# Packing the split low-rank gate weight into one 32-column stationary operand and folding its halves in the gate-up product

A Trainium2 kernel in Tile, reviewed for correctness before it was run.

## The reference

~~~python
import jax, jax.numpy as jnp
from jax import lax
import numpy as np
D_MODEL = 2048
BATCH = 1
SEQ = 256
DEPTH = 1
MEM_LEN = 256
EPS = 1e-6
GLA_HEADS = 4
GLA_DK = D_MODEL // (4 * GLA_HEADS)
GLA_DV = D_MODEL // (2 * GLA_HEADS)
GLA_GATE_RANK = 16
GLA_TAU = 16.0
GLA_CHUNK = 64
SG_GROUPS = 4
SG_DIM = D_MODEL // (2 * SG_GROUPS)
SG_CHUNK = 128
XA_HEADS = 4
XA_DIM = D_MODEL // (2 * XA_HEADS)
BRANCH_W = D_MODEL // 2
N_BRANCH = 3
D_FF = 256 * ((8 * D_MODEL // 3 + 255) // 256)
IN_SPLITS = (GLA_HEADS * GLA_DK,
             GLA_HEADS * GLA_DK,
             GLA_HEADS * GLA_DV,
             GLA_HEADS * GLA_DV,
             GLA_GATE_RANK,
             SG_GROUPS * SG_DIM,
             SG_GROUPS * SG_DIM,
             XA_HEADS * XA_DIM,
             N_BRANCH * D_MODEL)
IN_WIDTH = 12304
kernel_name = "hybrid_gla_gmlp_memxattn_macaron"
def rmsnorm(x, g):
    xf = x.astype(jnp.float32)
    y = xf * lax.rsqrt(jnp.mean(xf * xf, axis=-1, keepdims=True) + EPS)
    return (y * g.astype(jnp.float32)).astype(x.dtype)
def swiglu(h, w_gate, w_up, w_down):
    return (jax.nn.silu(h @ w_gate) * (h @ w_up)) @ w_down
def gla(q, k, v, log_a, r, out_norm):
    B, S, H, dk = q.shape
    dv = v.shape[-1]
    C = GLA_CHUNK
    n = S // C
    def to_chunks(t):
        return t.astype(jnp.float32).reshape(B, n, C, H, t.shape[-1]).transpose(1, 0, 3, 2, 4)
    qc = to_chunks(q) * (dk ** -0.5)
    kc, vc, gc = to_chunks(k), to_chunks(v), to_chunks(log_a)
    mask = jnp.tril(jnp.ones((C, C), dtype=bool))[:, :, None]
    def step(state, inp):
        qb, kb, vb, gb = inp
        b = jnp.cumsum(gb, axis=2)
        inter = jnp.einsum('bhtd,bhde->bhte', qb * jnp.exp(b), state)
        diff = b[:, :, :, None, :] - b[:, :, None, :, :]
        decay = jnp.exp(jnp.where(mask, diff, -jnp.inf))
        scores = jnp.einsum('bhtd,bhsd,bhtsd->bhts', qb, kb, decay)
        intra = jnp.einsum('bhts,bhse->bhte', scores, vb)
        b_last = b[:, :, -1:, :]
        new_state = (jnp.exp(b_last[:, :, 0, :])[..., None] * state
                     + jnp.einsum('bhsd,bhse->bhde', kb * jnp.exp(b_last - b), vb))
        return new_state, inter + intra
    s0 = jnp.zeros((B, H, dk, dv), jnp.float32)
    _, o = lax.scan(step, s0, (qc, kc, vc, gc))
    o = o.transpose(1, 0, 3, 2, 4).reshape(B, S, H, dv)
    o = o * lax.rsqrt(jnp.mean(o * o, axis=-1, keepdims=True) + EPS) * out_norm.astype(jnp.float32)
    o = o * jax.nn.silu(r.astype(jnp.float32))
    return o.reshape(B, S, H * dv).astype(v.dtype)
def spatial_gating(u_pre, v_pre, ln_g, ln_b, w_s, b_s):
    B, S, _ = u_pre.shape
    G, c, T = SG_GROUPS, SG_DIM, SG_CHUNK
    u = jax.nn.gelu(u_pre, approximate=False).reshape(B, S, G, c)
    v = jax.nn.gelu(v_pre, approximate=False).reshape(B, S, G, c).astype(jnp.float32)
    mu = jnp.mean(v, axis=-1, keepdims=True)
    var = jnp.mean((v - mu) ** 2, axis=-1, keepdims=True)
    v = (v - mu) * lax.rsqrt(var + EPS) * ln_g.astype(jnp.float32) + ln_b.astype(jnp.float32)
    v = v.reshape(B, S // T, T, G, c)
    w = w_s.astype(jnp.float32) * jnp.tril(jnp.ones((T, T), jnp.float32))
    v = jnp.einsum('gts,bnsgc->bntgc', w, v) + b_s.astype(jnp.float32).T[:, :, None]
    out = u.astype(jnp.float32) * v.reshape(B, S, G, c)
    return out.reshape(B, S, G * c).astype(u_pre.dtype)
def memory_attention(q, mem_n, w_kv_mem):
    B, S, H, dh = q.shape
    M = mem_n.shape[1]
    kv = mem_n @ w_kv_mem
    k, v = jnp.split(kv, 2, axis=-1)
    k = k.reshape(B, M, H, dh)
    v = v.reshape(B, M, H, dh)
    s = jnp.einsum('bshd,bmhd->bhsm', q, k).astype(jnp.float32) * (dh ** -0.5)
    p = jax.nn.softmax(s, axis=-1).astype(v.dtype)
    o = jnp.einsum('bhsm,bmhd->bshd', p, v)
    return o.reshape(B, S, H * dh)
def mixer(h, mem_n, w_in, gla_w_gate_up, gla_gate_bias, gla_out_norm,
          sg_ln_g, sg_ln_b, sg_w_s, sg_b_s, w_kv_mem, w_branch, w_out):
    B, S, D = h.shape
    offsets = []
    acc = 0
    for width in IN_SPLITS[:-1]:
        acc += width
        offsets.append(acc)
    proj = h @ w_in
    q, k, v, r, g_lr, su, sv, xq, gate_pre = jnp.split(proj, offsets, axis=-1)
    log_a = jax.nn.log_sigmoid((g_lr @ gla_w_gate_up + gla_gate_bias).astype(jnp.float32)) / GLA_TAU
    y_gla = gla(q.reshape(B, S, GLA_HEADS, GLA_DK), k.reshape(B, S, GLA_HEADS, GLA_DK),
                v.reshape(B, S, GLA_HEADS, GLA_DV), log_a.reshape(B, S, GLA_HEADS, GLA_DK),
                r.reshape(B, S, GLA_HEADS, GLA_DV), gla_out_norm)
    y_sg = spatial_gating(su, sv, sg_ln_g, sg_ln_b, sg_w_s, sg_b_s)
    y_xa = memory_attention(xq.reshape(B, S, XA_HEADS, XA_DIM), mem_n, w_kv_mem)
    gates = jax.nn.sigmoid(gate_pre.astype(jnp.float32)).reshape(B, S, N_BRANCH, D)
    merged = jnp.zeros((B, S, D), jnp.float32)
    for i, y in enumerate((y_gla, y_sg, y_xa)):
        merged = merged + gates[:, :, i, :] * (y @ w_branch[i]).astype(jnp.float32)
    return merged.astype(h.dtype) @ w_out
def setup_inputs(seed: int = 0) -> dict:
    key = jax.random.key(seed)
    ks = jax.random.split(key, 24)
    f32 = jnp.float32
    L, D = DEPTH, D_MODEL
    def nrm(k, shape, scale):
        return jax.random.normal(k, shape, f32) * scale
    def gain(k, shape):
        return 1.0 + 0.01 * jax.random.normal(k, shape, f32)
    return {
        "x": jax.random.normal(ks[0], (BATCH, SEQ, D), f32),
        "mem": jax.random.normal(ks[1], (BATCH, MEM_LEN, D), f32),
        "ffn1_norm": gain(ks[2], (L, D)),
        "ffn1_w_gate": nrm(ks[3], (L, D, D_FF), D ** -0.5),
        "ffn1_w_up": nrm(ks[4], (L, D, D_FF), D ** -0.5),
        "ffn1_w_down": nrm(ks[5], (L, D_FF, D), D_FF ** -0.5),
        "mix_norm": gain(ks[6], (L, D)),
        "mem_norm": gain(ks[7], (L, D)),
        "w_in": nrm(ks[8], (L, D, IN_WIDTH), D ** -0.5),
        "gla_w_gate_up": nrm(ks[9], (L, GLA_GATE_RANK, GLA_HEADS * GLA_DK), GLA_GATE_RANK ** -0.5),
        "gla_gate_bias": nrm(ks[10], (L, GLA_HEADS * GLA_DK), 0.01),
        "gla_out_norm": gain(ks[11], (L, GLA_HEADS, GLA_DV)),
        "sg_ln_g": gain(ks[12], (L, SG_GROUPS, SG_DIM)),
        "sg_ln_b": nrm(ks[13], (L, SG_GROUPS, SG_DIM), 0.01),
        "sg_w_s": nrm(ks[14], (L, SG_GROUPS, SG_CHUNK, SG_CHUNK), SG_CHUNK ** -0.5),
        "sg_b_s": gain(ks[15], (L, SG_GROUPS, SG_CHUNK)),
        "w_kv_mem": nrm(ks[16], (L, D, 2 * XA_HEADS * XA_DIM), D ** -0.5),
        "w_branch": nrm(ks[17], (L, N_BRANCH, BRANCH_W, D), BRANCH_W ** -0.5),
        "w_out": nrm(ks[18], (L, D, D), D ** -0.5),
        "ffn2_norm": gain(ks[19], (L, D)),
        "ffn2_w_gate": nrm(ks[20], (L, D, D_FF), D ** -0.5),
        "ffn2_w_up": nrm(ks[21], (L, D, D_FF), D ** -0.5),
        "ffn2_w_down": nrm(ks[22], (L, D_FF, D), D_FF ** -0.5),
        "final_norm": gain(ks[23], (D,)),
    }
def reference(x, mem, ffn1_norm, ffn1_w_gate, ffn1_w_up, ffn1_w_down, mix_norm, mem_norm,
              w_in, gla_w_gate_up, gla_gate_bias, gla_out_norm, sg_ln_g, sg_ln_b, sg_w_s, sg_b_s,
              w_kv_mem, w_branch, w_out, ffn2_norm, ffn2_w_gate, ffn2_w_up, ffn2_w_down, final_norm):
    for l in range(DEPTH):
        x = x + 0.5 * swiglu(rmsnorm(x, ffn1_norm[l]), ffn1_w_gate[l], ffn1_w_up[l], ffn1_w_down[l])
        h = rmsnorm(x, mix_norm[l])
        mem_n = rmsnorm(mem, mem_norm[l])
        x = x + mixer(h, mem_n, w_in[l], gla_w_gate_up[l], gla_gate_bias[l], gla_out_norm[l],
                      sg_ln_g[l], sg_ln_b[l], sg_w_s[l], sg_b_s[l], w_kv_mem[l], w_branch[l], w_out[l])
        x = x + 0.5 * swiglu(rmsnorm(x, ffn2_norm[l]), ffn2_w_gate[l], ffn2_w_up[l], ffn2_w_down[l])
    return rmsnorm(x, final_norm)
_first_inputs = setup_inputs
def setup_inputs(seed=0):
    import zlib
    import numpy as np
    out = dict(_first_inputs(seed))
    spreads = {}
    factors = {'ffn1_norm': 8.0,
     'mix_norm': 7.219,
     'mem_norm': 56.654,
     'gla_gate_bias': 64.0,
     'gla_out_norm': 64.0,
     'sg_ln_g': 64.0,
     'sg_ln_b': 64.0,
     'sg_b_s': 64.0,
     'ffn2_norm': 64.0,
     'final_norm': 33.163}
    for name, (base, spread) in spreads.items():
        noise = np.random.default_rng([zlib.crc32(name.encode()), seed]).standard_normal(out[name].shape)
        drawn = base * np.exp(spread * noise) if base else spread * noise
        out[name] = __import__('jax').numpy.asarray(drawn.astype(out[name].dtype))
    for name, factor in factors.items():
        out[name] = (out[name] * factor).astype(out[name].dtype)
    return out
_narrow_inputs = setup_inputs
def setup_inputs(seed=0):
    out = dict(_narrow_inputs(seed))
    wider = {'mem_norm': 3.43,
     'gla_out_norm': 7.28,
     'sg_ln_g': 10.82,
     'sg_ln_b': 10.07,
     'sg_b_s': 7.73,
     'ffn2_norm': 4.76,
     'final_norm': 6.46}
    for name, times in wider.items():
        mean = out[name].mean()
        out[name] = (mean + times * (out[name] - mean)).astype(out[name].dtype)
    return out
_drawn_inputs = setup_inputs
def setup_inputs(seed=0):
    import zlib
    import numpy as np
    out = dict(_drawn_inputs(seed))
    spreads = {}
    factors = {}
    for name, (base, spread) in spreads.items():
        noise = np.random.default_rng([zlib.crc32(name.encode()), seed]).standard_normal(out[name].shape)
        drawn = base * np.exp(spread * noise) if base else spread * noise
        out[name] = __import__('jax').numpy.asarray(drawn.astype(out[name].dtype))
    for name, factor in factors.items():
        out[name] = (out[name] * factor).astype(out[name].dtype)
    return out
~~~

## The kernel before

This version passed the check below.

~~~python
from contextlib import ExitStack
import concourse.bass as bass
import concourse.tile as tile
from concourse import mybir
from concourse._compat import with_exitstack
from concourse.masks import make_identity
F32 = mybir.dt.float32
F32R = mybir.dt.float32r
I32 = mybir.dt.int32
U8 = mybir.dt.uint8
AF = mybir.ActivationFunctionType
ALU = mybir.AluOpType
AX = mybir.AxisListType
PSUM = bass.MemoryType.PSUM
P = 128
S = 256
NB = S // P
D = 2048
KT = D // P
DFF = 5632
CW = 512
NCH = D // CW
EPS = 1e-6
HEADS = 4
DK = 128
DV = 256
RANK = 16
BW = 1024
OFF_Q, OFF_K, OFF_V, OFF_R = 0, 512, 1024, 2048
OFF_GLR, OFF_SU, OFF_SV, OFF_XQ, OFF_GATE = 3072, 3088, 4112, 5136, 6160
class Split:
    def __init__(self, new, n_tiles):
        n = (n_tiles + 7) // 8
        self.hi = [new([P, 8, S], F32R) for _ in range(n)]
        self.lo = [new([P, 8, S], F32R) for _ in range(n)]
    def h(self, kt, b):
        return self.hi[kt // 8][:, kt % 8, b * P : (b + 1) * P]
    def l(self, kt, b):
        return self.lo[kt // 8][:, kt % 8, b * P : (b + 1) * P]
    def four(self, kt, b):
        i, j = kt // 8, kt % 8
        return (
            self.hi[i][:, j : j + 4, b * P : (b + 1) * P],
            self.lo[i][:, j : j + 4, b * P : (b + 1) * P],
        )
@with_exitstack
def layer(ctx: ExitStack, tc: tile.TileContext, a: dict, out: bass.AP):
    nc = tc.nc
    cp = ctx.enter_context(tc.tile_pool(name="cp", bufs=1))
    big = ctx.enter_context(tc.tile_pool(name="big", bufs=17))
    wp = ctx.enter_context(tc.tile_pool(name="wp", bufs=3))
    tp = ctx.enter_context(tc.tile_pool(name="tp", bufs=5))
    sp = ctx.enter_context(tc.tile_pool(name="sp", bufs=4))
    pacc = ctx.enter_context(tc.tile_pool(name="pacc", bufs=4, space=PSUM))
    ptr = ctx.enter_context(tc.tile_pool(name="ptr", bufs=2, space=PSUM))
    psm = ctx.enter_context(tc.tile_pool(name="psm", bufs=2, space=PSUM))
    def slot(shape, dtype=F32):
        return big.tile(shape, dtype, name="m8", tag="m8")
    def tmp():
        return tp.tile([P, CW], F32, name="tmp", tag="tmp")
    def acc():
        return pacc.tile([P, CW], F32, name="acc", tag="acc")
    def trp():
        return ptr.tile([P, CW], F32, name="trp", tag="trp")
    def sml():
        return psm.tile([P, CW], F32, name="sml", tag="sml")
    x0 = a["x"][0]
    mem0 = a["mem"][0]
    queue = []
    def tick(n=1):
        for _ in range(n):
            while queue:
                try:
                    next(queue[0])
                    break
                except StopIteration:
                    queue.pop(0)
    def drain(gen=None):
        while queue and (gen is None or gen in queue):
            tick()
    def load(w, row, col, parts=1):
        raw = wp.tile([P, 4, CW], F32, name="raw", tag="raw")
        n = 4 // parts
        for i in range(0, 4, n):
            r = row + i * P
            nc.sync.dma_start(
                raw[:, i : i + n, :],
                w[r : r + n * P, col : col + CW].rearrange("(j p) n -> p j n", p=P),
            )
        return raw
    def split(raw, wh, wl):
        nc.scalar.copy(wh, raw)
        nc.vector.tensor_tensor(wl, raw, wh.bitcast(F32), op=ALU.subtract)
    def products(lhs, kt, b, wh, wl, acc, first, last):
        nc.tensor.matmul(acc, lhsT=lhs.h(kt, b), rhs=wh, start=first, stop=False)
        nc.tensor.matmul(acc, lhsT=lhs.h(kt, b), rhs=wl, start=False, stop=False)
        nc.tensor.matmul(acc, lhsT=lhs.l(kt, b), rhs=wh, start=False, stop=last)
    def gemm(lhs, n_tiles, w, row0, col0, accs, ticks=0, raws=(), tail=0):
        raws = list(raws)
        held = []
        for g0 in range(0, n_tiles, 4):
            raw = raws.pop(0) if raws else load(w, row0 + g0 * P, col0)
            late = g0 >= n_tiles - 4 * tail
            if late:
                both = [slot([P, 4, CW], F32R) for _ in range(2)]
                held.append((g0, *both))
            for h0 in (0, 2):
                if late:
                    wh, wl = (t[:, h0 : h0 + 2, :] for t in both)
                else:
                    wh = wp.tile([P, 2, CW], F32R, name="wh", tag="wh")
                    wl = wp.tile([P, 2, CW], F32R, name="wl", tag="wl")
                split(raw[:, h0 : h0 + 2, :], wh, wl)
                if late:
                    continue
                for b in range(NB):
                    for j in range(2):
                        kt = g0 + h0 + j
                        products(
                            lhs, kt, b, wh[:, j, :], wl[:, j, :], accs[b],
                            kt == 0, kt == n_tiles - 1,
                        )
                tick(ticks)
        for b in range(NB):
            for g0, wh, wl in held:
                for j in range(4):
                    kt = g0 + j
                    products(
                        lhs, kt, b, wh[:, j, :], wl[:, j, :], accs[b], kt == 0, kt == n_tiles - 1
                    )
    def transpose4(src):
        ps = trp()
        for j in range(4):
            nc.tensor.transpose(
                out=ps[:, j * P : (j + 1) * P], in_=src[:, j * P : (j + 1) * P], identity=ident
            )
        return ps
    def tsplit(src, dst, kt, b):
        ps = transpose4(src).rearrange("p (j t) -> p j t", t=P)
        hi, lo = dst.four(kt, b)
        nc.scalar.copy(hi, ps)
        nc.vector.tensor_tensor(lo, ps, hi.bitcast(F32), op=ALU.subtract)
    def square(src, ss, b, n):
        junk = tmp()
        nc.scalar.activation(junk, src, AF.Square, accum_out=ss[:, b, n : n + 1])
    def norm_piece(src, which, dst, ss, b, n):
        if ss is not None:
            square(src, ss, b, n)
        ps = transpose4(src)
        for j in range(4):
            kt = 4 * n + j
            g = gT[:, which * KT + kt : which * KT + kt + 1]
            pj = ps[:, j * P : (j + 1) * P]
            nc.scalar.activation(dst.h(kt, b), pj, AF.Copy, scale=g)
            nc.vector.scalar_tensor_tensor(
                out=dst.l(kt, b), in0=pj, scalar=g, in1=dst.h(kt, b).bitcast(F32),
                op0=ALU.mult, op1=ALU.subtract,
            )
    def rsqrt_mean(out_ap, sum_ap, n):
        w = sum_ap.shape[1]
        t = sp.tile([P, 8], F32, name="rs", tag="rs")
        nc.vector.tensor_scalar(
            out=t[:, :w], in0=sum_ap, scalar1=1.0 / n, scalar2=EPS, op0=ALU.mult, op1=ALU.add
        )
        nc.gpsimd.tensor_tensor(out_ap, t[:, :w], mhalf[:, :w], op=ALU.pow)
    def rstd_of(ss, rs, b):
        t = sp.tile([P, 1], F32, name="sst", tag="sst")
        nc.vector.tensor_reduce(t, ss[:, b, :], axis=AX.X, op=ALU.add)
        rsqrt_mean(rs[:, b : b + 1], t, D)
    def stats(name):
        return (
            cp.tile([P, NB, NCH], F32, name=f"ss_{name}"),
            cp.tile([P, NB], F32, name=f"rs_{name}"),
        )
    ident = cp.tile([P, P], F32, name="ident")
    make_identity(nc, ident)
    mhalf = cp.tile([P, 16], F32, name="mhalf")
    nc.gpsimd.memset(mhalf, -0.5)
    MEM, FFN1, MIX, FFN2 = range(4)
    gT = cp.tile([P, 68], F32, name="gT")
    bsT = gT[:, 64:68]
    w_kv = a["w_kv_mem"][0]
    def transposed_gains(src, rows):
        ps = trp()
        n = rows.stop - rows.start
        nc.tensor.transpose(out=ps[:, :n], in_=src, identity=ident[:n, :n])
        nc.vector.tensor_copy(gT[:, rows], ps[:, :n])
    ss_m, rs_m = stats("m")
    mem_s = [slot([P, NB, 2 * CW]) for _ in range(2)]
    memT = Split(slot, KT)
    gm = cp.tile([KT, P], F32, name="gm")
    nc.sync.dma_start(gm, a["mem_norm"][0].rearrange("(k p) -> k p", p=P))
    transposed_gains(gm, slice(0, KT))
    first = []
    for n in range(NCH):
        part = mem_s[n // 2][:, :, n % 2 * CW : (n % 2 + 1) * CW]
        nc.sync.dma_start(
            part, mem0[:, n * CW : (n + 1) * CW].rearrange("(b p) d -> p b d", p=P)
        )
        for b in range(NB):
            norm_piece(part[:, b, :], MEM, memT, None, b, n)
        if n < 3:
            first.append(load(w_kv, 4 * n * P, 0, parts=2 if n < 2 else 1))
    x_s = [slot([P, D]) for _ in range(NB)]
    ss_1, rs_1 = stats("1")
    xT = Split(slot, KT)
    gains = cp.tile([48 + 4, P], F32, name="gains")
    def mem_stats():
        for n in range(NCH):
            for b in range(NB):
                square(mem_s[n // 2][:, b, n % 2 * CW : (n % 2 + 1) * CW], ss_m, b, n)
        for b in range(NB):
            rstd_of(ss_m, rs_m, b)
    def load_x():
        for i, name in enumerate(("ffn1_norm", "mix_norm", "ffn2_norm")):
            nc.sync.dma_start(
                gains[i * KT : (i + 1) * KT, :], a[name][0].rearrange("(k p) -> k p", p=P)
            )
        nc.sync.dma_start(gains[48:52, :], a["sg_b_s"][0])
        transposed_gains(gains, slice(KT, 68))
        for b in range(NB):
            nc.sync.dma_start(x_s[b], x0[b * P : (b + 1) * P, :])
    def x_pieces():
        for n in range(NCH):
            for b in range(NB):
                norm_piece(x_s[b][:, n * CW : (n + 1) * CW], FFN1, xT, ss_1, b, n)
                yield
        for b in range(NB):
            rstd_of(ss_1, rs_1, b)
        yield
    def bcast(dst, vec):
        nc.gpsimd.dma_start(dst, vec.unsqueeze(0).to_broadcast([P, vec.shape[0]]))
    kTm = slot([P, 8, S])
    vm = slot([P, NB, BW])
    for c in range(4):
        accs = [acc() for _ in range(NB)]
        gemm(memT, KT, w_kv, 0, c * CW, accs, ticks=1, raws=first if c == 0 else ())
        if c == 0:
            mem_stats()
            load_x()
            queue.append(x_pieces())
        for b in range(NB):
            r = rs_m[:, b : b + 1]
            if c < 2:
                t = tmp()
                nc.scalar.activation(t, accs[b], AF.Copy, scale=r)
                pt = transpose4(t).rearrange("p (j t) -> p j t", t=P)
                nc.vector.tensor_copy(kTm[:, 4 * c : 4 * c + 4, b * P : (b + 1) * P], pt)
            else:
                nc.scalar.activation(
                    vm[:, b, (c - 2) * CW : (c - 1) * CW], accs[b], AF.Copy, scale=r
                )
    drain()
    def ffn(xT, rs, wg, wu, wd, after, begin=lambda: None, final=False):
        done = 0
        for part, n_ch in enumerate((6, 5)):
            hT = Split(slot, 4 * n_ch)
            for c in range(n_ch):
                col = (done + c) * CW
                pg = [acc() for _ in range(NB)]
                gemm(xT, KT, wg, 0, col, pg, ticks=1)
                sil = [tmp() for _ in range(NB)]
                for b in range(NB):
                    nc.scalar.activation(sil[b], pg[b], AF.Silu, scale=rs[:, b : b + 1])
                pu = [acc() for _ in range(NB)]
                gemm(xT, KT, wu, 0, col, pu, ticks=1)
                for b in range(NB):
                    nc.vector.scalar_tensor_tensor(
                        out=sil[b], in0=pu[b], scalar=rs[:, b : b + 1], in1=sil[b],
                        op0=ALU.mult, op1=ALU.mult,
                    )
                    tsplit(sil[b], hT, 4 * c, b)
            if part == 1:
                begin()
            for n in range(NCH):
                pd = [acc() for _ in range(NB)]
                ends = final and part == 1 and n == NCH - 1
                gemm(
                    hT, 4 * n_ch, wd, done * CW, n * CW, pd, ticks=1, tail=2 if ends else 0
                )
                for b in range(NB):
                    xs = x_s[b][:, n * CW : (n + 1) * CW]
                    nc.vector.scalar_tensor_tensor(
                        out=xs, in0=pd[b], scalar=0.5, in1=xs, op0=ALU.mult, op1=ALU.add
                    )
                    if part == 1:
                        after(xs, b, n)
            done += n_ch
    ss_2, rs_2 = stats("2")
    xT2 = None
    def begin_mixer():
        nonlocal xT2
        xT2 = Split(slot, KT)
    LEVELS = (64, 32, 16, 8, 4, 2, 1)
    masks = cp.tile([P, 8, P], U8, name="masks")
    tri = cp.tile([P, P], F32, name="tri")
    wsT = cp.tile([P, 4, P], F32, name="wsT")
    gup = cp.tile([RANK, CW], F32, name="gup")
    gh = cp.tile([P, KT, RANK], F32R, name="gh")
    gl = cp.tile([P, KT, RANK], F32R, name="gl")
    def prepare():
        it, ip, ix, lt = (tp.tile([P, P], I32, name="it", tag="tmp") for _ in range(4))
        nc.gpsimd.iota(it, [[1, P]], base=0, channel_multiplier=0)
        nc.gpsimd.iota(ip, [[0, P]], base=0, channel_multiplier=1)
        nc.vector.tensor_tensor(ix, it, ip, op=ALU.bitwise_xor)
        nc.vector.tensor_tensor(lt, it, ip, op=ALU.is_gt)
        nc.vector.tensor_scalar(
            out=masks[:, 7, :], in0=ix, scalar1=0, scalar2=None, op0=ALU.is_equal
        )
        yield
        at = tp.tile([P, 4, P], F32, name="at", tag="tmp")
        for i, m in enumerate(LEVELS):
            nc.vector.scalar_tensor_tensor(
                out=at[:, 0, :], in0=ix, scalar=m, in1=lt, op0=ALU.is_ge, op1=ALU.mult
            )
            nc.vector.scalar_tensor_tensor(
                out=masks[:, i, :], in0=ix, scalar=2 * m, in1=at[:, 0, :],
                op0=ALU.is_lt, op1=ALU.mult,
            )
        yield
        nc.gpsimd.memset(tri, 1.0 / 16.0)
        nc.gpsimd.affine_select(
            out=tri, in_=tri, pattern=[[1, P]], compare_op=ALU.is_ge, fill=0.0,
            base=0, channel_multiplier=-1,
        )
        yield
        ws = tp.tile([P, 4, P], F32, name="ws", tag="tmp")
        nc.gpsimd.dma_start(ws, a["sg_w_s"][0].rearrange("g t s -> t g s"))
        nc.gpsimd.affine_select(
            out=ws, in_=ws, pattern=[[0, 4], [-1, P]], compare_op=ALU.is_ge, fill=0.0,
            base=0, channel_multiplier=1,
        )
        yield
        pw = transpose4(ws.rearrange("p g s -> p (g s)"))
        nc.vector.tensor_copy(wsT.rearrange("p g t -> p (g t)"), pw)
        nc.gpsimd.dma_start(gup, a["gla_w_gate_up"][0])
        graw = tp.tile([P, KT, RANK], F32, name="graw", tag="tmp")
        nc.gpsimd.dma_start(
            graw,
            a["w_in"][0][:, OFF_GLR : OFF_GLR + RANK].rearrange("(k p) n -> p k n", p=P),
        )
        for _ in range(8):
            yield
        nc.scalar.copy(gh, graw)
        nc.vector.tensor_tensor(gl, graw, gh.bitcast(F32), op=ALU.subtract)
        yield
    queue.append(prepare())
    kept = tc.dram_tile([S, D], F32, name="kept")
    def to_mixer(xs, b, n):
        norm_piece(xs, MIX, xT2, ss_2, b, n)
        nc.gpsimd.dma_start(kept[b * P : (b + 1) * P, n * CW : (n + 1) * CW], xs)
    ffn(
        xT, rs_1, a["ffn1_w_gate"][0], a["ffn1_w_up"][0], a["ffn1_w_down"][0],
        to_mixer,
        begin_mixer,
    )
    drain()
    for b in range(NB):
        rstd_of(ss_2, rs_2, b)
    w_in = a["w_in"][0]
    rq = cp.tile([P, NB], F32, name="rq")
    nc.vector.tensor_scalar_mul(rq, rs_2, DK ** -0.5)
    rx = cp.tile([P, NB], F32, name="rx")
    nc.vector.tensor_scalar_mul(rx, rs_2, DV ** -0.5)
    def project(col, n, leave):
        for c in range(n):
            accs = [acc() for _ in range(NB)]
            gemm(xT2, KT, w_in, 0, col + c * CW, accs, ticks=1)
            for b in range(NB):
                leave(c, b, accs[b])
    glr = cp.tile([RANK, S], F32, name="glr")
    def low_rank():
        pg = sml()
        for kt in range(KT):
            hi = xT2.hi[kt // 8][:, kt % 8, :]
            lo = xT2.lo[kt // 8][:, kt % 8, :]
            for i, (w, m) in enumerate(((gh, hi), (gl, hi), (gh, lo))):
                nc.tensor.matmul(
                    pg[:RANK, :S], lhsT=w[:, kt, :], rhs=m,
                    start=(kt == 0 and i == 0), stop=(kt == KT - 1 and i == 2),
                )
        nc.vector.tensor_copy(glr, pg[:RANK, :S])
    su = slot([P, NB, BW])
    sv = slot([P, NB, BW])
    def into(dst, func, r):
        def leave(c, b, ps):
            nc.scalar.activation(
                dst[:, b, c * CW : (c + 1) * CW], ps, func, scale=r[:, b : b + 1]
            )
        return leave
    project(OFF_SU, 2, into(su, AF.Gelu, rs_2))
    project(OFF_SV, 2, into(sv, AF.Gelu, rs_2))
    low_rank()
    y_sg = y_xa = y_gla = None
    def spatial():
        nonlocal y_sg
        ln = slot([P, 2, BW])
        bcast(ln[:, 0, :], a["sg_ln_g"][0].rearrange("g c -> (g c)"))
        bcast(ln[:, 1, :], a["sg_ln_b"][0].rearrange("g c -> (g c)"))
        mv = cp.tile([P, NB, 4, 2], F32, name="mv")
        rv = cp.tile([P, NB * 4], F32, name="rv")
        for b in range(NB):
            for g in range(4):
                st = sp.tile([P, 6], F32, name="st", tag="st")
                nc.vector.bn_stats(st, sv[:, b, g * DV : (g + 1) * DV])
                nc.vector.bn_aggr(mv[:, b, g, :], st)
            yield
        rsqrt_mean(rv, mv.rearrange("p b g m -> p (b g) m")[:, :, 1], 1)
        yield
        for b in range(NB):
            for g in range(4):
                vg = sv[:, b, g * DV : (g + 1) * DV]
                nc.vector.tensor_scalar(
                    out=vg, in0=vg, scalar1=mv[:, b, g, 0:1],
                    scalar2=rv[:, b * 4 + g : b * 4 + g + 1],
                    op0=ALU.subtract, op1=ALU.mult,
                )
            yield
            nc.vector.tensor_tensor(sv[:, b, :], sv[:, b, :], ln[:, 0, :], op=ALU.mult)
            nc.gpsimd.tensor_tensor(sv[:, b, :], sv[:, b, :], ln[:, 1, :], op=ALU.add)
            yield
        y_sg = Split(slot, 8)
        for b in range(NB):
            for gg in range(2):
                pv = sml()
                t = tmp()
                for g2 in range(2):
                    g = 2 * gg + g2
                    pg = pv[:, g2 * DV : (g2 + 1) * DV]
                    nc.tensor.matmul(
                        pg, lhsT=wsT[:, g, :], rhs=sv[:, b, g * DV : (g + 1) * DV],
                        start=True, stop=True,
                    )
                    nc.vector.scalar_tensor_tensor(
                        out=t[:, g2 * DV : (g2 + 1) * DV], in0=pg, scalar=bsT[:, g : g + 1],
                        in1=su[:, b, g * DV : (g + 1) * DV], op0=ALU.add, op1=ALU.mult,
                    )
                yield
                tsplit(t, y_sg, 4 * gg, b)
                yield
    queue.append(spatial())
    xqT = slot([P, 8, S])
    def to_T(dst_of, r):
        def leave(c, b, ps):
            t = tmp()
            nc.scalar.activation(t, ps, AF.Copy, scale=r[:, b : b + 1])
            pt = transpose4(t).rearrange("p (j t) -> p j t", t=P)
            nc.vector.tensor_copy(dst_of(c, b), pt)
        return leave
    project(OFF_XQ, 2, to_T(lambda c, b: xqT[:, 4 * c : 4 * c + 4, b * P : (b + 1) * P], rx))
    def attend():
        nonlocal y_xa
        y_xa = Split(slot, 8)
        for b in range(NB):
            tok = slice(b * P, (b + 1) * P)
            for hh in range(2):
                sc = sml()
                for h2 in range(2):
                    h = 2 * hh + h2
                    for j in range(2):
                        nc.tensor.matmul(
                            sc[:, h2 * S : (h2 + 1) * S], lhsT=xqT[:, 2 * h + j, tok],
                            rhs=kTm[:, 2 * h + j, :], start=(j == 0), stop=(j == 1),
                        )
                yield
                mx = sp.tile([P, 2], F32, name="mx", tag="mx")
                sm = sp.tile([P, 2], F32, name="sm", tag="sm")
                nc.vector.tensor_reduce(
                    mx, sc.rearrange("p (h m) -> p h m", m=S), axis=AX.X, op=ALU.max, negate=True
                )
                pr = tmp()
                for h2 in range(2):
                    nc.scalar.activation(
                        pr[:, h2 * S : (h2 + 1) * S], sc[:, h2 * S : (h2 + 1) * S], AF.Exp,
                        bias=mx[:, h2 : h2 + 1], accum_out=sm[:, h2 : h2 + 1],
                    )
                nc.vector.reciprocal(sm, sm)
                yield
                pt = transpose4(pr)
                pT = tmp()
                nc.vector.tensor_copy(pT, pt)
                yield
                po = sml()
                t = tmp()
                for h2 in range(2):
                    h = 2 * hh + h2
                    ph = po[:, h2 * DV : (h2 + 1) * DV]
                    for j in range(2):
                        nc.tensor.matmul(
                            ph, lhsT=pT[:, (2 * h2 + j) * P : (2 * h2 + j + 1) * P],
                            rhs=vm[:, j, h * DV : (h + 1) * DV], start=(j == 0), stop=(j == 1),
                        )
                    nc.vector.tensor_scalar_mul(
                        t[:, h2 * DV : (h2 + 1) * DV], ph, sm[:, h2 : h2 + 1]
                    )
                yield
                tsplit(t, y_xa, 4 * hh, b)
                yield
    queue.append(attend())
    qkT = slot([P, 2, HEADS, S])
    v_s = slot([P, NB, BW])
    r_s = slot([P, NB, BW])
    cum = slot([P, 2, HEADS, S])
    def log_decay():
        zz = slot([P, 2, NB, CW])
        bias = tmp()
        bcast(bias, a["gla_gate_bias"][0])
        for b in range(NB):
            pz = sml()
            nc.tensor.matmul(
                pz, lhsT=glr[:, b * P : (b + 1) * P], rhs=gup, start=True, stop=True
            )
            nc.vector.scalar_tensor_tensor(
                out=zz[:, 0, b, :], in0=pz, scalar=rs_2[:, b : b + 1], in1=bias,
                op0=ALU.mult, op1=ALU.add,
            )
        yield
        z, e = zz[:, 0], zz[:, 1]
        nc.vector.scalar_tensor_tensor(
            out=e, in0=z, scalar=-1.0, in1=z, op0=ALU.mult, op1=ALU.min
        )
        nc.scalar.activation(e, e, AF.Exp)
        nc.scalar.activation(e, e, AF.Ln, bias=1.0)
        nc.vector.scalar_tensor_tensor(
            out=z, in0=z, scalar=0.0, in1=e, op0=ALU.min, op1=ALU.subtract
        )
        yield
        for b in range(NB):
            pb = sml()
            for h in range(HEADS):
                nc.tensor.matmul(
                    pb[:, h * P : (h + 1) * P], lhsT=zz[:, 0, b, h * DK : (h + 1) * DK], rhs=tri,
                    start=True, stop=True,
                )
            nc.vector.tensor_copy(
                cum[:, 0, :, b * P : (b + 1) * P], pb.rearrange("p (h t) -> p h t", t=P)
            )
            yield
    def linear_attention():
        nonlocal y_gla
        qT, kT = qkT[:, 0], qkT[:, 1]
        sc = slot([P, 3, HEADS, P])
        nc.gpsimd.memset(sc[:, 0:2], 0.0)
        c, e = cum[:, 0], cum[:, 1]
        flat = lambda t: t.rearrange("p h t -> p (h t)")
        def level(qs, ks, mask):
            for b in range(NB):
                pss = sml()
                for h in range(HEADS):
                    nc.tensor.matmul(
                        pss[:, h * P : (h + 1) * P], lhsT=ks[:, h, b * P : (b + 1) * P],
                        rhs=qs[:, h, b * P : (b + 1) * P], start=True, stop=True,
                    )
                nc.vector.copy_predicated(
                    sc[:, b], masks[:, mask, :].unsqueeze(1).to_broadcast([P, HEADS, P]),
                    pss.rearrange("p (h t) -> p h t", t=P),
                )
        level(qT, kT, 7)
        yield
        for i, m in enumerate(LEVELS):
            cg = flat(c).rearrange("p (g m) -> p g m", m=2 * m)
            eg = flat(e).rearrange("p (g m) -> p g m", m=2 * m)
            mid = cg[:, :, m - 1 : m].to_broadcast([P, 512 // m, m])
            nc.vector.tensor_tensor(eg[:, :, :m], mid, cg[:, :, :m], op=ALU.subtract)
            nc.vector.tensor_tensor(eg[:, :, m:], cg[:, :, m:], mid, op=ALU.subtract)
            nc.scalar.activation(e, e, AF.Exp)
            qk = slot([P, 2, HEADS, S])
            nc.vector.tensor_tensor(qk[:, 0], qT, e, op=ALU.mult)
            nc.gpsimd.tensor_tensor(qk[:, 1], kT, e, op=ALU.mult)
            yield
            yield
            level(qk[:, 0], qk[:, 1], i)
            yield
        mid = c[:, :, P - 1 : P].to_broadcast([P, HEADS, P])
        nc.vector.tensor_tensor(e[:, :, :P], mid, c[:, :, :P], op=ALU.subtract)
        nc.scalar.activation(e[:, :, :P], e[:, :, :P], AF.Exp)
        nc.scalar.activation(e[:, :, P:], c[:, :, P:], AF.Exp)
        nc.vector.tensor_tensor(e[:, :, :P], e[:, :, :P], kT[:, :, :P], op=ALU.mult)
        nc.vector.tensor_tensor(e[:, :, P:], e[:, :, P:], qT[:, :, P:], op=ALU.mult)
        yield
        pss = sml()
        for h in range(HEADS):
            nc.tensor.matmul(
                pss[:, h * P : (h + 1) * P], lhsT=e[:, h, :P], rhs=e[:, h, P:],
                start=True, stop=True,
            )
        nc.vector.tensor_copy(sc[:, 2], pss.rearrange("p (h t) -> p h t", t=P))
        yield
        y_gla = Split(slot, 8)
        for b in range(NB):
            for hh in range(2):
                po = sml()
                so = sp.tile([P, 2], F32, name="so", tag="so")
                ro = sp.tile([P, 2], F32, name="ro", tag="ro")
                t = tmp()
                for h2 in range(2):
                    h = 2 * hh + h2
                    ph = po[:, h2 * DV : (h2 + 1) * DV]
                    vv = [v_s[:, i, h * DV : (h + 1) * DV] for i in range(NB)]
                    if b == 1:
                        nc.tensor.matmul(ph, lhsT=sc[:, 2, h, :], rhs=vv[0], start=True, stop=False)
                    nc.tensor.matmul(ph, lhsT=sc[:, b, h, :], rhs=vv[b], start=(b == 0), stop=True)
                yield
                for h2 in range(2):
                    nc.scalar.activation(
                        t[:, h2 * DV : (h2 + 1) * DV], po[:, h2 * DV : (h2 + 1) * DV], AF.Square,
                        accum_out=so[:, h2 : h2 + 1],
                    )
                rsqrt_mean(ro, so, DV)
                for h2 in range(2):
                    h = 2 * hh + h2
                    nc.vector.scalar_tensor_tensor(
                        out=t[:, h2 * DV : (h2 + 1) * DV], in0=po[:, h2 * DV : (h2 + 1) * DV],
                        scalar=ro[:, h2 : h2 + 1], in1=r_s[:, b, h * DV : (h + 1) * DV],
                        op0=ALU.mult, op1=ALU.mult,
                    )
                yield
                tsplit(t, y_gla, 4 * hh, b)
                yield
    queue.append(log_decay())
    project(OFF_Q, 1, to_T(lambda c, b: qkT[:, 0, :, b * P : (b + 1) * P], rq))
    project(OFF_K, 1, to_T(lambda c, b: qkT[:, 1, :, b * P : (b + 1) * P], rs_2))
    project(OFF_V, 2, into(v_s, AF.Copy, rs_2))
    project(OFF_R, 2, into(r_s, AF.Silu, rs_2))
    on = slot([P, BW])
    bcast(on, a["gla_out_norm"][0].rearrange("h d -> (h d)"))
    for b in range(NB):
        nc.gpsimd.tensor_tensor(r_s[:, b, :], r_s[:, b, :], on, op=ALU.mult)
    gla_gen = linear_attention()
    queue.append(gla_gen)
    merged = [slot([P, D]) for _ in range(NB)]
    w_br = a["w_branch"][0]
    for i in (1, 2, 0):
        for n in range(NCH):
            pg = [acc() for _ in range(NB)]
            gemm(xT2, KT, w_in, 0, OFF_GATE + i * D + n * CW, pg, ticks=1)
            gate = [tmp() for _ in range(NB)]
            for b in range(NB):
                nc.scalar.activation(gate[b], pg[b], AF.Sigmoid, scale=rs_2[:, b : b + 1])
            if i == 0 and n == 0:
                drain()
                mT = Split(slot, KT)
            y = (y_gla, y_sg, y_xa)[i]
            pb = [acc() for _ in range(NB)]
            gemm(y, 8, w_br[i], 0, n * CW, pb, ticks=1)
            for b in range(NB):
                ms = merged[b][:, n * CW : (n + 1) * CW]
                if i == 1:
                    nc.vector.tensor_tensor(ms, pb[b], gate[b], op=ALU.mult)
                else:
                    nc.vector.tensor_tensor(gate[b], pb[b], gate[b], op=ALU.mult)
                    nc.vector.tensor_tensor(ms, ms, gate[b], op=ALU.add)
                if i == 0:
                    tsplit(ms, mT, 4 * n, b)
    ss_3, rs_3 = stats("3")
    xT3 = Split(slot, KT)
    x_s = [slot([P, D]) for _ in range(NB)]
    for b in range(NB):
        nc.gpsimd.dma_start(x_s[b], kept[b * P : (b + 1) * P, :])
    for n in range(NCH):
        po = [acc() for _ in range(NB)]
        gemm(mT, KT, a["w_out"][0], 0, n * CW, po)
        for b in range(NB):
            xs = x_s[b][:, n * CW : (n + 1) * CW]
            nc.vector.tensor_tensor(xs, po[b], xs, op=ALU.add)
            norm_piece(xs, FFN2, xT3, ss_3, b, n)
    for b in range(NB):
        rstd_of(ss_3, rs_3, b)
    ss_4, rs_4 = stats("4")
    gf = slot([P, D])
    bcast(gf, a["final_norm"])
    def last(xs, b, n):
        square(xs, ss_4, b, n)
        nc.vector.tensor_tensor(xs, xs, gf[:, n * CW : (n + 1) * CW], op=ALU.mult)
        if n < NCH - 1:
            return
        rstd_of(ss_4, rs_4, b)
        r = rs_4[:, b : b + 1]
        for i in range(NCH):
            xi = x_s[b][:, i * CW : (i + 1) * CW]
            if i % 2:
                nc.scalar.activation(xi, xi, AF.Copy, scale=r)
            else:
                nc.vector.tensor_scalar_mul(xi, xi, r)
            nc.sync.dma_start(out[0, b * P : (b + 1) * P, i * CW : (i + 1) * CW], xi)
    ffn(
        xT3, rs_3, a["ffn2_w_gate"][0], a["ffn2_w_up"][0], a["ffn2_w_down"][0], last, final=True
    )
_INS = [
    "x", "mem", "ffn1_norm", "ffn1_w_gate", "ffn1_w_up", "ffn1_w_down", "mix_norm", "mem_norm",
    "w_in", "gla_w_gate_up", "gla_gate_bias", "gla_out_norm", "sg_ln_g", "sg_ln_b", "sg_w_s",
    "sg_b_s", "w_kv_mem", "w_branch", "w_out", "ffn2_norm", "ffn2_w_gate", "ffn2_w_up",
    "ffn2_w_down", "final_norm",
]
def kernel(**inputs):
    import numpy as _np
    import concourse.bacc as _bacc
    import concourse.tile as _tile
    from concourse import mybir as _mybir
    from concourse.bass_utils import run_bass_kernel_spmd as _run
    nc = _bacc.Bacc("TRN2", target_bir_lowering=False, num_devices=1)
    arrays, args = {}, {}
    for name in _INS:
        v = _np.ascontiguousarray(inputs[name])
        arrays[f"in_{name}_dram"] = v
        args[name] = nc.dram_tensor(
            f"in_{name}_dram", v.shape, _mybir.dt.from_np(v.dtype), kind="ExternalInput"
        ).ap()
    res = nc.dram_tensor("out_0_dram", (1, S, D), F32, kind="ExternalOutput").ap()
    with _tile.TileContext(nc, schedule_with_timeline_sim=True) as tc:
        layer(tc, args, res)
    r = _run(nc, [arrays], core_ids=[0])
    return r.results[0]["out_0_dram"]
~~~

## The change

The rank-16 gate projection held the rounded and residual parts of its weight in two tiles and issued three matmuls per contraction tile. The change puts both parts side by side in one tile `ghl` of 32 columns, so each contraction tile needs only two matmuls, one for the high part of the activations and one for the low part. The 32-row result keeps the contributions of the two weight parts apart. Loading `gla_w_gate_up` twice, on partitions 0–15 and 16–31 of `gup`, lets the following gate-up matmul add them in its own contraction.

~~~diff
--- before.py
+++ after.py
@@ -294,11 +294,10 @@
     LEVELS = (64, 32, 16, 8, 4, 2, 1)
     masks = cp.tile([P, 8, P], U8, name="masks")
     tri = cp.tile([P, P], F32, name="tri")
     wsT = cp.tile([P, 4, P], F32, name="wsT")
-    gup = cp.tile([RANK, CW], F32, name="gup")
-    gh = cp.tile([P, KT, RANK], F32R, name="gh")
-    gl = cp.tile([P, KT, RANK], F32R, name="gl")
+    gup = cp.tile([2 * RANK, CW], F32, name="gup")
+    ghl = cp.tile([P, KT, 2 * RANK], F32R, name="ghl")
     def prepare():
         it, ip, ix, lt = (tp.tile([P, P], I32, name="it", tag="tmp") for _ in range(4))
         nc.gpsimd.iota(it, [[1, P]], base=0, channel_multiplier=0)
         nc.gpsimd.iota(ip, [[0, P]], base=0, channel_multiplier=1)
@@ -332,16 +331,18 @@
         )
         yield
         pw = transpose4(ws.rearrange("p g s -> p (g s)"))
         nc.vector.tensor_copy(wsT.rearrange("p g t -> p (g t)"), pw)
-        nc.gpsimd.dma_start(gup, a["gla_w_gate_up"][0])
+        for i in range(2):
+            nc.gpsimd.dma_start(gup[i * RANK : (i + 1) * RANK, :], a["gla_w_gate_up"][0])
         graw = tp.tile([P, KT, RANK], F32, name="graw", tag="tmp")
         nc.gpsimd.dma_start(
             graw,
             a["w_in"][0][:, OFF_GLR : OFF_GLR + RANK].rearrange("(k p) n -> p k n", p=P),
         )
         for _ in range(8):
             yield
+        gh, gl = ghl[:, :, :RANK], ghl[:, :, RANK:]
         nc.scalar.copy(gh, graw)
         nc.vector.tensor_tensor(gl, graw, gh.bitcast(F32), op=ALU.subtract)
         yield
     queue.append(prepare())
@@ -367,20 +368,20 @@
             accs = [acc() for _ in range(NB)]
             gemm(xT2, KT, w_in, 0, col + c * CW, accs, ticks=1)
             for b in range(NB):
                 leave(c, b, accs[b])
-    glr = cp.tile([RANK, S], F32, name="glr")
+    glr = cp.tile([2 * RANK, S], F32, name="glr")
     def low_rank():
         pg = sml()
         for kt in range(KT):
             hi = xT2.hi[kt // 8][:, kt % 8, :]
             lo = xT2.lo[kt // 8][:, kt % 8, :]
-            for i, (w, m) in enumerate(((gh, hi), (gl, hi), (gh, lo))):
+            for i, m in enumerate((hi, lo)):
                 nc.tensor.matmul(
-                    pg[:RANK, :S], lhsT=w[:, kt, :], rhs=m,
-                    start=(kt == 0 and i == 0), stop=(kt == KT - 1 and i == 2),
+                    pg[: 2 * RANK, :S], lhsT=ghl[:, kt, :], rhs=m,
+                    start=(kt == 0 and i == 0), stop=(kt == KT - 1 and i == 1),
                 )
-        nc.vector.tensor_copy(glr, pg[:RANK, :S])
+        nc.vector.tensor_copy(glr, pg[: 2 * RANK, :S])
     su = slot([P, NB, BW])
     sv = slot([P, NB, BW])
     def into(dst, func, r):
         def leave(c, b, ps):
~~~

## The check

The check is the build for the chip, then a run in the instruction-level simulator with its race detector on. The run must end, and the outputs must be finite and agree with the reference within bounds. The ways it can end:

A. it passes
B. a data race: two accesses to the same memory (SBUF, PSUM or DRAM) that nothing orders, a PSUM bank conflict among them
C. a semaphore race: a wait that different increments can meet, or an increment or clear that is not ordered with a wait and can change what the wait sees
D. deadlock or hang: instructions wait on each other for ever, whether the build finds the cycle, the simulator stops, or the run times out
E. NaN or inf turns up in an output or on the way
F. wrong values: finite, but they differ from the reference by more than the check allows
G. a read of memory that was never written or still holds another tile's data, or an access out of bounds
H. the build refuses the kernel: no space, an operand or instruction that the hardware rules do not allow, or a check of the builder such as low-precision accumulation
I. the chip stops the program with an error

## The review, before the run

**Algebra.** With `lhsT=ghl[:, kt, :]`, rows 0–15 of `pg` collect gh·(hi+lo) and rows 16–31 collect gl·(hi+lo). The unchanged matmul in `log_decay`, `lhsT=glr[:, b * P : (b + 1) * P], rhs=gup`, now contracts over 32 partitions. Because `gup` holds the same 16 rows twice, it yields (gh+gl)ᵀ(hi+lo)·W_up. This is the old sum plus the gl·lo term that used to be dropped. `rs_2` and the bias are still applied afterwards. Numerics are equal or slightly better.

**Accumulation flags.** There are 16 contraction tiles with two matmuls each, 32 in all. `start` holds only at kt=0, i=0 and `stop` only at kt=15, i=1, so the old `i == 2` was updated. All 32 matmuls write the same `pg[: 2 * RANK, :S]`, which is 32 partitions by 256 fp32 columns. That is 1 KiB of one bank and exactly one 32-partition quadrant. No second group is open in that tile.

**PSUM evacuation.** `nc.vector.tensor_copy(glr, pg[: 2 * RANK, :S])` reads exactly the written rows and columns. `glr` has become `[2 * RANK, S]`, so the shapes agree. The tile framework orders the copy after the last matmul.

**Writes of `ghl`.** `gh` and `gl` are strided views, 16 of every 32 columns, with shape [128, 16, 16] matching `graw`. ScalarE writes `gh`. VectorE reads `gh.bitcast(F32)` and writes `gl`. The read-after-write dependency orders the two engines, and the bytes they write are disjoint. Together they cover all 32 columns of all 16 tiles, so no matmul reads an unwritten element. Both writers emit F32R, as `split` and `tsplit` already do. Bitcasting a strided slice is not new either: `hi.bitcast(F32)` in `tsplit` does it.

**Order in the code.** `prepare()` is queued before `ffn`, and `drain()` follows it. Both writes to `ghl` and both loads of `gup` are therefore traced before `low_rank()` and `log_decay()`. `gh` and `gl` are now locals of `prepare`, and nothing outside still names them; `low_rank` uses `ghl`.

**Loads of `gup`.** Two GpSimd DMAs write partitions 0–15 and 16–31. The regions are disjoint and the DRAM source is only read. The `log_decay` matmul depends on both, and Tile generates the waits. Starting a DMA destination at partition 16 is harmless. No compute operand starts there, since `glr`, `gup` and `pg` all start at partition 0.

**Space.** `ghl` takes 16·32·4 = 2048 bytes per partition, against 1024 + 1024 for the two old tiles. `gup` stays at 2 KiB and `glr` at 1 KiB per partition, because only the partition count grows. The `big`, `tmp` and `sml` tags see the same tiles in the same order, and `prepare` has the same number of yields. No new slot cycle arises, and PSUM remains 4+2+2 = 8 banks.

**Matmul legality.** The stationary operand is [128, 32], contiguous, and the moving operand is [128, 256]; both are F32R. The F32R matmuls in the kernel before already used 16 and 128 columns. The fp32 gate-up matmul has K=32 on both operands.

**VectorE operands.** `graw` and `gh` both start at partition 0, so the mismatched-quadrant hazard between two SBUF inputs, described on the Trainium skill's "VectorE: DVE Perf Modes" page, does not apply.

**Least trusted place.** The interleaved views in `ghl` deserve the least trust: one VectorE instruction reads half of a tile and writes the other half. If dependencies were tracked by bounding range, the effect would be extra ordering between instructions that are already ordered, not a missing wait.

Chances: A 0.94, B 0.01, C 0.005, D 0.01, E 0.005, F 0.01, G 0.005, H 0.01, I 0.005.

Forecast: A

## The result

The version passed the check. It also gave the right result on a Trainium2 chip.

## Which parts matter

Each of these was run through the same check:

- the change without its part at lines 336 to 336 (from `nc.gpsimd.dma_start(gup, a["gla_w_gate_up"][0])`) of the kernel before: was refused by the build ("AssertionError: in_.size() = 8192, out.size() = 16384 in_.shape = (16, 512), out.shape = (32, 512) /   line 261, in ffn: gemm(xT, KT, wg, 0, col, pg, ticks=1) /   line 123, in gemm: tick(ticks)")

## Why

**The sum.** `ghl[:, kt, :]` carries the rounded weight in columns 0–15 and the residual in columns 16–31. After 16 contraction tiles, rows 0–15 of `pg` hold the gh products and rows 16–31 the gl products, each taken with hi and with lo. Nothing in `low_rank` adds the two halves.

The addition happens in the unchanged gate-up matmul, `lhsT=glr[:, b * P : (b + 1) * P], rhs=gup`, which now contracts over 32 partitions. It is right only because `gup` holds the same 16 rows twice. The result is the old three products plus gl·lo.

**The second load of `gup`.** The run with this part left out restores `nc.gpsimd.dma_start(gup, a["gla_w_gate_up"][0])` against a tile of 32 rows. The build refuses it: `in_.shape = (16, 512), out.shape = (32, 512)`. A forgotten duplicate in that form is therefore caught by shape and does not end in wrong numbers.

Loading only `gup[:RANK, :]` would keep the shapes equal. Rows 16–31 would then be read without ever being written, which the simulator holds as NaN (not run).

**Tracing order.** The printed lines of the traceback name `gemm(xT, KT, wg, 0, col, pg, ticks=1)` although the faulty line is in `prepare()`, because `tick` advances that generator. The count agrees. Four yields precede the `gup` loads, so tick 5 issues them, and the first gate gemm has 4·2 = 8 ticks.

The eight yields after the `graw` load end ticks 5 to 12. Tick 13 writes `gh` and `gl`, inside the next gemm, the one on `wu`. Both lie far ahead of `low_rank()`, and the `drain()` after the first `ffn` call closes the matter.

**Writers of `ghl`.** ScalarE writes the view `ghl[:, :, :RANK]`. VectorE reads that view and writes `ghl[:, :, RANK:]`. The read of `gh` orders VectorE after ScalarE, and the written bytes do not overlap. Together they fill all 32 columns, so the matmuls read no unwritten byte.

**The accumulation group.** The 32 matmuls write one region, `pg[: 2 * RANK, :S]`. The start flag is set only at kt=0, i=0, and the stop test moved to `i == 1`. The Trainium skill's page "PSUM — Partial Sum Buffer" says that a starting matmul clears the written-bits of its whole bank in the quadrants it touches.

Leaving aside whether a matmul output may start at partition 16, two separate groups, one per weight part, each with its own start and interleaved on partitions 0–15 and 16–31 of one bank, would share one quadrant. The second start would clear bits that the first group needs (not run). A single 32-column operand avoids this. A stale `i == 2` would have left the group without a stop flag; how the simulator would treat that is not run.

**Shapes and space.** `glr` and its copy both grew to `2 * RANK` rows. `ghl` takes 2048 bytes per partition, the same as the two tiles it replaces.

**Not settled.** The pass does not show how much the residual rows, or the added gl·lo term, matter to the bounds. The code shows 32 matmuls in place of 48, but no timing is shown.

## On a chip

The result states that this version was also right on a Trainium2 chip, so the simulator pass does not stand alone. What one right run leaves open is timing that varies from run to run. Here that rests on the waits the framework derives from the tile accesses in the code; no repeated chip runs are shown.

## The review in hindsight

The forecast was right. The deciding step was following the 32-row result into a matmul that the change does not touch: "This is the old sum plus the gl·lo term that used to be dropped." With the check that all 32 matmuls share one region and one start, this accounted for every product in the new sum.

The order in the code was also sound, and the traceback of the refused run bears out that `prepare()` advances inside the gemms of `ffn`.

One remark stood on assertion: "Starting a DMA destination at partition 16 is harmless." No rule was cited for it; the passing runs bear it out. The review gave least trust to the interleaved views of `ghl`. It could also have pointed at the doubled `gup`, the one place where the sum depends on duplicated data. It did state that dependence, so this is a matter of emphasis rather than an error.

## What to carry to other kernels

When two weight parts are packed into one stationary operand, find the later instruction that adds the halves, and check that its other operand is filled for every new row. When a tile grows, revisit each copy into it: a whole-tile DMA from the old source was refused here by shape, but a sliced load would not meet that test. Keep the packed product one accumulation group with one start, since the PSUM page of the Trainium skill puts the written-bits of one bank in a 32-partition quadrant under a single clear. When generators are advanced from other functions, the printed lines of a traceback may show the callers that ticked them and not the function at fault.
